# A change to a kernel

A Trainium2 kernel in raw Bass. Each change is traced through the code before it is run; then its result is given, and at the end why.

## The inputs

From the reference program:

~~~python
D_MODEL = 1024
BATCH = 1
SEQ = 512
DEPTH = 1
DEC_BATCH = 1
DEC_SEQ = 64
PAST_LEN = 256
CHUNK = 64
GLA_HEADS = 4
GLA_DK = 64
GLA_DV = 128
GLA_LOWRANK = 16
GLA_TAU = 16.0
GLA_BLOCK = 16
ATT_HEADS = 8
ATT_KV_HEADS = 2
ATT_HD = 64
IDX_HEADS = 4
IDX_DIM = 64
TOPK_MAX = 256
D_FF = 2816
EPS = 1e-6
GLA_QK = GLA_HEADS * GLA_DK
GLA_V = GLA_HEADS * GLA_DV
ATT_Q = ATT_HEADS * ATT_HD
ATT_KV = ATT_KV_HEADS * ATT_HD
MIX_WIDTH = GLA_V + ATT_Q
IN_WIDTH = 2 * GLA_QK + GLA_V + GLA_LOWRANK + GLA_V + ATT_Q + 2 * ATT_KV + IDX_HEADS * IDX_DIM + IDX_DIM + IDX_HEADS
kernel_name = 'hybrid_gla_dsa_macaron_stream_step'
_drawn_inputs = setup_inputs
def setup_inputs(seed: int = 0) -> dict:
    key = jax.random.key(seed)
    ks = iter(jax.random.split(key, 40))
    f32 = jnp.float32
    def nrm(shape, scale):
        return jax.random.normal(next(ks), shape, f32) * scale
    def gain(shape):
        return 1.0 + 0.02 * jax.random.normal(next(ks), shape, f32)
    D = D_MODEL
    return {
        'x_prompt': nrm((BATCH, SEQ, D), 1.0),
        'x_sample': nrm((DEC_BATCH, DEC_SEQ, D), 1.0),
        'c_prompt': nrm((BATCH, D), 1.0),
        'c_sample': nrm((DEC_BATCH, D), 1.0),
        'cache_k': nrm((DEPTH, DEC_BATCH, PAST_LEN, ATT_KV_HEADS, ATT_HD), 1.0),
        'cache_v': nrm((DEPTH, DEC_BATCH, PAST_LEN, ATT_KV_HEADS, ATT_HD), 1.0),
        'cache_idx_k': nrm((DEPTH, DEC_BATCH, PAST_LEN, IDX_DIM), 1.0),
        'state_gla': nrm((DEPTH, DEC_BATCH, GLA_HEADS, GLA_DK, GLA_DV), 0.5),
        'w_ada': nrm((DEPTH, D, 9 * D), 0.5 * D ** -0.5),
        'b_ada': nrm((DEPTH, 9 * D), 0.02),
        'g_ffn1': gain((DEPTH, D)),
        'w1_gate': nrm((DEPTH, D, D_FF), D ** -0.5),
        'w1_up': nrm((DEPTH, D, D_FF), D ** -0.5),
        'w1_down': nrm((DEPTH, D_FF, D), D_FF ** -0.5),
        'g_mix': gain((DEPTH, D)),
        'w_in': nrm((DEPTH, D, IN_WIDTH), D ** -0.5),
        'w_a2': nrm((DEPTH, GLA_LOWRANK, GLA_QK), GLA_LOWRANK ** -0.5),
        'b_a': nrm((DEPTH, GLA_QK), 0.1),
        'g_gla': gain((DEPTH, GLA_DV)),
        'g_q': gain((DEPTH, ATT_HD)),
        'g_k': gain((DEPTH, ATT_HD)),
        'w_out': nrm((DEPTH, MIX_WIDTH, D), MIX_WIDTH ** -0.5),
        'g_ffn2': gain((DEPTH, D)),
        'w2_gate': nrm((DEPTH, D, D_FF), D ** -0.5),
        'w2_up': nrm((DEPTH, D, D_FF), D ** -0.5),
        'w2_down': nrm((DEPTH, D_FF, D), D_FF ** -0.5),
        'g_out': gain((DEPTH, D)),
    }
def setup_inputs(seed=0):
    import zlib
    import numpy as np
    out = dict(_drawn_inputs(seed))
    spreads = {}
    factors = {'cache_k': 23.844,
     'state_gla': 3.783,
     'g_ffn1': 8.0,
     'g_gla': 179.603,
     'g_q': 200.0,
     'g_k': 25.048,
     'g_ffn2': 22.531,
     'g_out': 21.742,
     'cache_v': 8.0,
     'cache_idx_k': 6.005}
    for name, (base, spread) in spreads.items():
        noise = np.random.default_rng([zlib.crc32(name.encode()), seed]).standard_normal(out[name].shape)
        drawn = base * np.exp(spread * noise) if base else spread * noise
        out[name] = __import__('jax').numpy.asarray(drawn.astype(out[name].dtype))
    for name, factor in factors.items():
        out[name] = (out[name] * factor).astype(out[name].dtype)
    return out
~~~

## The kernel

This version passes the check below. Parts that the changes do not touch are left out, as marked.

~~~python
from contextlib import ExitStack
import numpy as np
import concourse.bass as bass
from concourse import mybir
ALU = mybir.AluOpType
ACT = mybir.ActivationFunctionType
F32 = mybir.dt.float32
F32R = mybir.dt.float32r
I32 = mybir.dt.int32
P = 128
D = 1024
KD = D // P
DFF = 2816
NF = DFF // P
NPROMPT = 512
NSAMPLE = 64
T = NPROMPT + NSAMPLE
HALF = T // 2
PAST = 256
LSAMPLE = PAST + NSAMPLE
CREDIT = 2
LAG = 4
SPARE = 2
GLA_HEADS, GLA_DK, GLA_DV, LOWRANK, GBLOCK = 4, 64, 128, 16, 16
# ... lines 25 to 35 left out
NZ = 22
# ... lines 37 to 45 left out
NCONST = sum(w for _, w in CONST_AT.values())
def program(nc, I, O):
    with ExitStack() as ctx:
        at = [-(-nc.sbuf_base // 64) * 64]
        def place(name, shape, dt=F32, offset=None):
            size = 4 * int(np.prod(shape[1:]))
            if offset is None:
                offset = at[0]
                at[0] += -(-size // 32) * 32
            return nc.alloc_sbuf_tensor_at(name, list(shape), dt, offset=offset)
        x = place("x", [P, KD, T])
        mod = place("mod", [P, 9 * KD, 2])
# ... lines 58 to 62 left out
        ones = place("ones", [P, P])
        sumsq = place("sumsq", [P, T])
        rstd = place("rstd", [P, T])
        tmp_a = place("tmp_a", [P, 2, T])
        tmp_b = place("tmp_b", [P, 2, T])
        cond_at = at[0]
        cond_all = place("cond_all", [P, 2, D])
# ... lines 70 to 73 left out
        ada = place("ada", [P, 2, D])
        h_at = at[0]
        h_hi = place("h_hi", [P, KD, T], F32R)
        h_lo = place("h_lo", [P, KD, T], F32R)
        g_at = at[0]
        g_hi = place("g_hi", [P, NF, T], F32R)
        g_lo = place("g_lo", [P, NF, T], F32R)
# ... lines 81 to 90 stand in the diff
        at[0] = g_at
        z = place("z", [P, NZ, T])
        const = place("const", [P, NCONST])
        score = place("score", [P, 4, 512])
# ... lines 95 to 100 left out
        w_a2 = place("w_a2", [LOWRANK, 2 * P])
# ... lines 102 to 110 left out
        after = at[0]
# ... lines 112 to 127 left out
        def c(name, rows=P):
            a, w = CONST_AT[name]
            return const[0:rows, a:a + w]
# ... lines 131 to 137 left out
        acc = ctx.enter_context(nc.psum_tensor("acc", [P, 4, 512], F32))
        aux = ctx.enter_context(nc.psum_tensor("aux", [P, 4, 512], F32))
        def sem(name):
            return ctx.enter_context(nc.semaphore(name))
        def accumulator(b):
            return acc[:, 2 * b:2 * b + 2, 0:HALF]
        def wide(b):
            return aux[:, 2 * b:2 * b + 2, 0:HALF]
        unused_products = aux[:, 2:4, :]
        scaled_x = tmp_a[:, 0, :], tmp_a[:, 1, :], sumsq[:, :]
# ... lines 148 to 156 stand in the diff
        cond_ready, cond_all_ready, start_sum, ada_step, ada_kept = (
            sem(n) for n in ("cond_ready", "cond_all_ready", "start_sum", "ada_step", "ada_kept"))
        mod_ready, shift_ready = sem("mod_ready"), sem("shift_ready")
        consts_ready, sq_ready, sumsq_ready, ss_ready, rms_ready, rstd_ready, scaled, shifted, h_ready = (
            sem(n) for n in ("consts_ready", "sq_ready", "sumsq_ready", "ss_ready", "rms_ready", "rstd_ready",
                             "scaled", "shifted", "h_ready"))
        silu_ready, g_full, g_rounded, g_ready, x_part, x_added, square_made = (
            sem(n) for n in ("silu_ready", "g_full", "g_rounded", "g_ready", "x_part", "x_added", "square_made"))
        z_ready, mix_rounded, mix_ready = sem("z_ready"), sem("mix_rounded"), sem("mix_ready")
        iw_made, iw_ready, logit_made, relu_ready, logit_used = (
            sem(n) for n in ("iw_made", "iw_ready", "logit_made", "relu_ready", "logit_used"))
        top_found, top_taken, tick = sem("top_found"), sem("top_taken"), sem("tick")
        za_made, log_ready, decay_ready, exp_ready, gla_in_ready = (
            sem(n) for n in ("za_made", "log_ready", "decay_ready", "exp_ready", "gla_in_ready"))
        qk_sq, qk_ss, qk_rms, qk_rstd, qk_wide, qk_ready = (
            sem(n) for n in ("qk_sq", "qk_ss", "qk_rms", "qk_rstd", "qk_wide", "qk_ready"))
        v_turned, v_ready = sem("v_turned"), sem("v_ready")
        tok_made, tok_ready, block_ready, attn_made, attn_ready, u_made, s_ready, inter_made, o_ready, s_first = (
            sem(n) for n in ("tok_made", "tok_ready", "block_ready", "attn_made", "attn_ready", "u_made",
                             "s_ready", "inter_made", "o_ready", "s_first"))
        o_within, attn_zero, q_zero, q_apart = sem("o_within"), sem("attn_zero"), sem("q_zero"), sem("q_apart")
        gla_sq, gla_ss, gla_ss_kept, gla_rms, gla_rstd, gla_wide = (
            sem(n) for n in ("gla_sq", "gla_ss", "gla_ss_kept", "gla_rms", "gla_rstd", "gla_wide"))
        s_made, s_biased, p_exp, p_ready, pT_made, pT_ready, pv_made, att_ready = (
            sem(n) for n in ("s_made", "s_biased", "p_exp", "p_ready", "pT_made", "pT_ready", "pv_made",
                             "att_ready"))
        y_ready, y_gained, y_pool_ready = sem("y_ready"), sem("y_gained"), sem("y_pool_ready")
        Y_POOL, Y_VECTOR = (1, 3, 6), (0, 2, 4, 5, 7)
        stored, y_stored = sem("stored"), sem("y_stored")
        act_step, vec_step = sem("act_step"), sem("vec_step")
        FFN1, DOWN1, Z0, WOUT, FFN2, DOWN2 = np.cumsum([0, 2 * NF, 4 * KD, NZ, KD, 2 * NF]).tolist()
# ... lines 188 to 200 left out
        def _(sp):
            def load(u, slot, source, nk=KD):
                sp.wait_ge(split, u + 1)
                sp.dma_start(raw[:, slot, 0:nk, :], source.rearrange("p (k n) -> p k n", k=nk)).then_inc(raw_in[slot], 16)
# ... lines 205 to 211 stand in the diff
                    load(f * 2 + first, 0, w_gate[f])
                    load(f * 2 + (first + 1), 1, w_up[f])
                    if n == 1:
                        load_pair(f)
# ... lines 216 to 218 left out
                with sp.Fori(0, KD // 4) as i:
                    for j in range(2):
                        load_down(i, j)
                        if n == 1:
                            load_pair(i * 2 + (NF + j))
                with sp.Fori(KD // 4, KD // 2) as i:
# ... lines 225 to 250 stand in the diff
                for j in range(2):
                    load(i * 2 + (Z0 + j), j, I["w_in"][i * 2 + j])
                load_pair(i + (NF + KD // 2))
            sp.wait_ge(used, Z0 + CREDIT)
            for dst, name in ((const[:, :], "const"), (small[:, 0:6], "small"), (w_a2[:, :], "w_a2"),
                              (kT_sample[:, 0:PAST], "cache_kT"), (ikT_sample[:, 0:PAST], "cache_ikT"),
                              (v_sample[:, 0:2, :], "cache_v"), (state_in[:, :, :], "state")):
                sp.dma_start(dst, I[name]).then_inc(mixer_in, 16)
            with sp.Fori(2, NZ // 2) as i:
                for j in range(2):
                    load(i * 2 + (Z0 + j), j, I["w_in"][i * 2 + j])
            for j in range(2):
                load(WOUT + j, j, I["w_out"][j])
            sp.wait_ge(v_ready, 2)
            sp.dma_start(O["ikT"], z[0:HD, IK, :]).then_inc(stored, 16)
            sp.dma_start(O["vT"], z[:, AV, :]).then_inc(stored, 16)
            sp.wait_ge(qk_ready, 5)
            sp.dma_start(O["kT"], z[:, AK, :]).then_inc(stored, 16)
            sp.wait_ge(s_ready, NPROMPT // GBLOCK)
            sp.dma_start(O["state_prompt"], state[:, :, (NPROMPT // GBLOCK) % 9, :]).then_inc(stored, 16)
            sp.wait_ge(s_ready, STEPS)
            sp.dma_start(O["state_sample"], state[:, :, (STEPS + 1) % 9, :]).then_inc(stored, 16)
# ... lines 273 to 276 left out
            for k in range(KD):
                if k in Y_POOL:
                    sp.wait_ge(y_pool_ready, Y_POOL.index(k) + 1)
                else:
                    sp.wait_ge(y_ready, Y_VECTOR.index(k) + 1)
                sp.dma_start(O["yT"][:, k, :], y[:, k, :]).then_inc(y_stored, 16)
            sp.wait_ge(y_stored, 16 * KD)
            sp.wait_ge(stored, 16 * 5)
        @block.gpsimd
        def _(pool):
            pool.sem_inc(split, CREDIT)
            pool.memset(ones[:, :], 1.0).then_inc(consts_ready, 1)
# ... lines 289 to 314 left out
            pool.wait_ge(z_ready, NZ + SPARE)
            pool.wait_ge(split, WOUT + 2 + CREDIT)
# ... lines 317 to 319 left out
            for i, (t0, nt, _, _) in enumerate(TILES):
                for half in range(nt // (4 * GBLOCK)):
                    blocks = slice(4 * half, 4 * half + 4)
                    pool.wait_ge(tok_ready, i + 1)
                    if i:
                        pool.wait_ge(u_made, 8 * i - 4 + 4 * half)
                    pool.tensor_tensor(
# ... lines 327 to 329 left out
                        ALU.mult).then_inc(block_ready, 1)
# ... lines 331 to 341 left out
            for n, k in enumerate(Y_POOL):
                pool.wait_ge(y_gained, n + 1)
                pool.tensor_tensor(y[:, k, :], y[:, k, :], rstd[:, :], ALU.mult).then_inc(y_pool_ready, 1)
        @block.scalar
        def _(act):
            steps = [0]
            for s in (z_ready, silu_ready):
                act.sem_inc(s, SPARE)
            def settle(ins):
                steps[0] += 1
                ins.then_inc(act_step, 1)
                act.wait_ge(act_step, steps[0])
            def round_unit(n, u, slot, nk=KD):
                act.wait_ge(raw_in[slot], n)
                act.wait_ge(used, u + 1)
                act.activation(w_hi[:, slot, 0:nk, :], raw[:, slot, 0:nk, :], ACT.Copy).then_inc(rounded, 1)
            def round_next(u, slot, nk=KD):
                round_unit(16 * (u // 2 + 1), u, slot, nk)
            def rms(n):
                for half in range(2):
                    act.wait_ge(ss_ready, 2 * n + half + 1)
                    act.activation(rstd[:, HALF * half:HALF * (half + 1)], aux[:, half, 0:HALF], ACT.Sqrt, bias=eps,
                                   scale=1.0 / D).then_inc(rms_ready, 1)
            def norm(n, shift_at):
                act.preload_act_table(ACT.Sqrt)
                rms(n)
                if n:
# ... lines 369 to 375 stand in the diff
                    act.wait_ge(scaled, KD * n + k + 1)
                    for s, cols in enumerate((slice(0, NPROMPT), slice(NPROMPT, T))):
                        ins = act.activation(h_hi[:, k, cols], scaled_x[k % 3][:, cols], ACT.Identity,
                                             bias=mod[:, shift_at + k, s:s + 1])
                    ins.then_inc(shifted, 1)
            def ffn(n, first, down_first, next_size):
                done = NF * (n - 1)
                def silu(f):
                    act.wait_ge(used, f * 2 + (first + 1 + CREDIT))
                    act.wait_ge(g_full, f + (done + SPARE))
                    act.activation(halves(tmp_a[:, 0, :]), accumulator(0), ACT.Silu).then_inc(silu_ready, 1)
                act.preload_act_table(ACT.Silu)
# ... lines 388 to 397 left out
                    for q in range(8):
                        round_unit(i * 64 + (8 * down_first + 16 * (q // 2) + 32), i * 8 + (down_first + 2 + q), q % 2,
                                   DOWN_PARTS[q % 2][1])
                for q in range(6):
# ... lines 402 to 417 stand in the diff
                for j in range(2):
                    round_unit(i * 16 + (8 * Z0 + 32), i * 2 + (Z0 + 2 + j), j)
                    act.wait_ge(used, i * 2 + (Z0 + j + 1 + CREDIT))
                    act.activation(halves(z[:, bass.ds(i * 2 + j, 1), :].rearrange("p o n -> p (o n)")), accumulator(j),
# ... lines 422 to 425 left out
            act.activation(iw[:, 0:3, :], aux[:, 0, 0:96].rearrange("p (i n) -> p i n", i=3), ACT.Copy,
                           scale=(IDX_HEADS * HD) ** -0.5)
            act.activation(iw[0:NSAMPLE, 3, :], aux[0:NSAMPLE, 0, 96:128], ACT.Copy,
                           scale=(IDX_HEADS * HD) ** -0.5).then_inc(iw_ready, 1)
            for m in range(4 * IDX_HEADS):
# ... lines 431 to 434 left out
                act.activation(tmp_a[0:nq, m % 2, 0:nk], aux[0:nq, 1 + m % 3, 0:nk], ACT.Relu).then_inc(relu_ready, 1)
# ... lines 436 to 457 left out
            act.activation(v_prompt[:, :, :], aux[:, 0, :].rearrange("p (i n) -> p i n", i=4), ACT.Copy).then_inc(v_ready, 1)
            act.activation(v_sample[0:NSAMPLE, 2, :], aux[0:NSAMPLE, 1, 0:P], ACT.Copy).then_inc(v_ready, 1)
# ... lines 460 to 468 left out
            def turned_tile(i):
# ... lines 470 to 476 left out
                act.activation(k_tok[0:nt, :], acc[0:nt, 1, 0:2 * P], ACT.Copy).then_inc(tok_ready, 1)
# ... lines 478 to 484 left out
            def gla_step(n):
# ... lines 486 to 492 left out
                if (b == 6 and i) or n == STEPS + 3:
# ... lines 494 to 496 left out
                    act.activation(rstd[0:4, t0:t0 + nt], acc[0:4, 1, 2 * P:2 * P + nt], ACT.Copy).then_inc(gla_ss_kept, 1)
            def turned(m):
# ... lines 499 to 507 left out
                act.activation(probs_t[:, 0:full, r, 0:nq], src[:, 0:full, 0:nq], ACT.Copy).then_inc(pT_ready, 1)
            def gathered(g):
# ... lines 510 to 513 left out
                act.activation(z[rows, AQ:AQ + 4, t0:t0 + nq],
                               aux[rows, 2, :].rearrange("p (r q) -> p r q", r=4)[:, :, 0:nq], ACT.Copy).then_inc(att_ready, 1)
            turned_tile(0)
            act.preload_act_table(ACT.Exp)
            for r in range(2):
                rows = slice(GLA_DK * r, GLA_DK * (r + 1))
                act.activation(q_half[rows, :, r, :], z[rows, GQ:GQ + 2, :], ACT.Copy).then_inc(q_apart, 1)
            for m in range(SLOTS + 1):
# ... lines 522 to 536 left out
                if m == SLOTS:
                    for k in range(GLA_HEADS):
                        act.wait_ge(gla_in_ready, 2 + 2 * (k + 1))
                        act.activation(h_hi[:, k, :], z[:, GV + k, :], ACT.Copy).then_inc(mix_rounded, 1)
            act.wait_ge(att_ready, len(TILES) * KV_HEADS)
            for k in range(4, KD):
                act.activation(h_hi[:, k, :], z[:, AQ + k - 4, :], ACT.Copy).then_inc(mix_rounded, 1)
# ... lines 544 to 550 left out
            for k in Y_POOL:
                act.activation(y[:, k, :], x[:, k, :], ACT.Copy, scale=gains[:, 3, k:k + 1]).then_inc(y_gained, 1)
        @block.tensor
        def _(pe):
            pe.sem_inc(used, CREDIT)
            def product(u, slot, b, operand_hi, operand_lo, ks, first=True, last=True):
                pe.wait_ge(split, u + (1 + CREDIT))
                for n, k in enumerate(ks):
                    for m, (w, a) in enumerate(((w_hi, operand_hi), (w_hi, operand_lo), (w_lo, operand_hi))):
                        for half in range(2):
                            ins = pe.matmul(acc[:, 2 * b + half, 0:HALF], w[:, slot, n, :],
                                            a[:, k, HALF * half:HALF * (half + 1)],
                                            start=first and n == 0 and m == 0, stop=last and n == len(ks) - 1 and m == 2)
                ins.then_inc(used, 1)
            def product_pair(u, arrived, before):
                pe.wait_ge(split, u + 2 + CREDIT)
                for step in range(KD + LAG):
                    for b, k in ((0, step), (1, step - LAG)):
# ... lines 569 to 571 left out
                            pe.wait_ge(arrived, before + k + 1)
                        for m, (w, a) in enumerate(((w_hi, h_hi), (w_hi, h_lo), (w_lo, h_hi))):
                            for half in range(2):
                                ins = pe.matmul(acc[:, 2 * b + half, 0:HALF], w[:, b, k, :], a[:, k, HALF * half:HALF * (half + 1)],
                                                start=k == 0 and m == 0, stop=k == KD - 1 and m == 2)
# ... lines 577 to 588 stand in the diff
                done = NF * (n - 1)
                def hidden(f):
                    pe.wait_ge(silu_ready, f + (done + SPARE))
                    product(f * 2 + first, 0, 0, h_hi, h_lo, range(KD))
                    pe.wait_ge(g_full, f + (done + SPARE))
                    product(f * 2 + (first + 1), 1, 1, h_hi, h_lo, range(KD))
                pe.wait_ge(silu_ready, done + SPARE)
                pe.wait_ge(g_full, done + SPARE)
# ... lines 597 to 601 left out
                for j in range(2):
                    pe.wait_ge(g_full if j else silu_ready, NF * n + SPARE)
                    for q, (k0, nk) in enumerate(DOWN_PARTS):
                        if j == 0:
                            pe.wait_ge(g_ready, NF * (n - 1) + k0 + nk + SPARE)
                        product(down_first + 4 * j + q, q % 2, j, g_hi, g_lo, range(k0, k0 + nk), q == 0, q == 3)
                with pe.Fori(1, KD // 2) as i:
                    for j in range(2):
                        pe.wait_ge(x_added, i * 2 + (2 * KD * (n - 1) + j - 1 + SPARE))
                        for q, (k0, nk) in enumerate(DOWN_PARTS):
                            product(i * 8 + (down_first + 4 * j + q), q % 2, j, g_hi, g_lo, range(k0, k0 + nk),
# ... lines 613 to 637 stand in the diff
                    pe.wait_ge(z_ready, i * 2 + (j - 1 + SPARE))
                    product(i * 2 + (Z0 + j), j, j, h_hi, h_lo, range(KD))
            pe.wait_ge(x_added, KD + SPARE)
            product_pair(Z0, h_ready, KD)
            z_pair(1)
            pe.wait_ge(z_ready, 4 + SPARE)
            pe.wait_ge(mixer_in, MIXER_LOADS)
            pe.wait_ge(ada_kept, BESIDE + SPARE)
            for n, (t0, nq, _, _) in enumerate(TILES[1:]):
                ins = pe.transpose(aux[0:nq, 0, 32 * n:32 * n + 32], z[0:32, GA, t0:t0 + nq], ident[0:32, 0:32])
            ins.then_inc(iw_made, 1)
            for m in range(4 * IDX_HEADS):
                t0, nq, nk, _ = TILES[1 + m // IDX_HEADS]
                h = m % IDX_HEADS
                rows = slice(HD * (h % 2), HD * (h % 2) + HD)
# ... lines 653 to 667 left out
            pe.wait_ge(z_ready, AV + 1 + SPARE)
# ... lines 669 to 671 left out
            pe.transpose(aux[0:NSAMPLE, 1, 0:P], z[:, AV, NPROMPT:T], ident).then_inc(v_turned, 1)
# ... lines 673 to 813 left out
            pe.wait_ge(z_ready, NZ + SPARE)
# ... lines 815 to 817 left out
            def head_scores(m):
# ... lines 819 to 824 left out
                pe.matmul(aux[0:nq, 0, 0:nk], z[rows, AQ + r, t0:t0 + nq], keys, start=True, stop=True).then_inc(s_made, 1)
# ... lines 826 to 846 left out
            with pe.Fori(1, KD // 2) as i:
                for j in range(2):
                    pe.wait_ge(x_added, i * 2 + (KD + j - 1 + SPARE))
# ... lines 850 to 853 left out
        def _(vec):
            steps = [0]
            for s in (x_added, g_full, g_ready, ada_step, ada_kept, top_taken, sumsq_ready):
                vec.sem_inc(s, SPARE)
            def mark(ins):
                steps[0] += 1
                ins.then_inc(vec_step, 1)
                return steps[0]
            def settle(ins):
                vec.wait_ge(vec_step, mark(ins))
            def modulate(n, scale_at, gate_at):
                wide = gains[:, n, :].rearrange("p (k o) -> p k o", o=1).to_broadcast([P, KD, 2])
                settle(vec.tensor_scalar(scale[:, :, :], mod[:, scale_at:scale_at + KD, :], 1.0, None, ALU.add))
                vec.tensor_tensor(scale[:, :, :], scale[:, :, :], wide, ALU.mult).then_inc(mod_ready, 1)
            def out_gate(gate_at, factor):
                settle(vec.tensor_scalar(gate[:, :, :], mod[:, gate_at:gate_at + KD, :], factor, None, ALU.mult))
            def norm_rstd(n):
                for half in range(2):
                    vec.wait_ge(rms_ready, 2 * n + half + 1)
                    part = rstd[:, HALF * half:HALF * (half + 1)]
                    vec.reciprocal(part, part).then_inc(rstd_ready, 1)
# ... lines 875 to 895 left out
            def pair(p):
                vec.wait_ge(ada_kept, p + SPARE)
                for j in range(2):
                    vec.wait_ge(ada_in[j], p * 16 + 16)
                    for s in range(2):
                        vec.wait_ge(ada_step, p * 4 + (2 * j + s + SPARE))
                        vec.tensor_tensor_reduce(unused_products, halves(ada[:, j, :]), halves(cond_all[:, s, :]), 1.0, 0.0,
                                                 ALU.mult, ALU.add, ada_part[:, 2 * j + s:2 * j + s + 1]).then_inc(ada_step, 1)
                vec.wait_ge(ada_step, p * 4 + (4 + SPARE))
                units = mod[:, bass.ds(p * 2 + 2 * KD, 2), :].rearrange("p u s -> p (u s)")
                vec.tensor_tensor(units, units, ada_part, ALU.add).then_inc(ada_kept, 1)
            def add_out(d, b, count, made, squared, last_chunk=False):
                vec.wait_ge(used, made)
                a = accumulator(b)
                for lo, hi, s, last in ((0, HALF, 0, 0), (HALF, NPROMPT, 0, 0), (NPROMPT, T, 1, 1)):
                    part = a[:, lo // HALF, lo % HALF:lo % HALF + hi - lo]
                    xs = x[:, bass.ds(d, 1), lo:hi].rearrange("p o n -> p (o n)")
                    gs = gate[:, bass.ds(d, 1), s:s + 1].rearrange("p o n -> p (o n)")
                    ins = vec.scalar_tensor_tensor(xs, part, gs, xs, ALU.mult, ALU.add)
                    if last:
                        ins.then_inc(x_added, 1)
                    else:
                        ins.then_inc(x_part, 1)
                vec.wait_ge(x_added, count + (1 + SPARE))
                vec.wait_ge(x_part, count * 2 + 2)
                if last_chunk:
                    for half in range(2):
                        xs = x[:, d, HALF * half:HALF * (half + 1)]
                        vec.tensor_tensor(tmp_b[:, b, HALF * half:HALF * (half + 1)], xs, xs, ALU.mult).then_inc(last_square, 1)
# ... lines 925 to 931 stand in the diff
                settle(vec.memset(sumsq[:, :], 0.0))
            def ffn(n, added):
                down_first = DOWN1 if n == 1 else DOWN2
                done = NF * (n - 1)
                def hidden(f):
                    if n == 1:
                        pair(f)
                    vec.wait_ge(silu_ready, f + (done + 1) + SPARE)
                    vec.wait_ge(used, f * 2 + ((FFN1 if n == 1 else FFN2) + 2 + CREDIT))
                    vec.wait_ge(g_ready, f + done + SPARE)
                    vec.tensor_tensor(halves(tmp_a[:, 1, :]), halves(tmp_a[:, 0, :]), accumulator(1), ALU.mult).then_inc(g_full, 1)
                    vec.wait_ge(g_full, f + (done + 1) + SPARE)
# ... lines 944 to 948 left out
                with vec.Fori(0, NF // 2) as i:
                    for s in range(2):
                        hidden(i * 2 + s)
                if n == 1:
# ... lines 953 to 959 stand in the diff
                with vec.Fori(0, KD // 4) as i:
                    for j in range(2):
                        if n == 1:
                            pair(i * 2 + (NF + j))
                        added_chunk(i, j)
# ... lines 965 to 986 stand in the diff
                vec.wait_ge(shift_ready, n + 1)
                for k in (2 * n, 2 * n + 1):
# ... lines 989 to 1006 stand in the diff
            norm_rstd(1)
            norm(1, 3 * KD)
            with vec.Fori(0, 2) as i:
                pair(i + (NF + KD // 2))
            vec.wait_ge(mixer_in, MIXER_LOADS)
            vec.wait_ge(z_ready, 4 + SPARE)
            mark(vec.tensor_copy(ikT_sample[:, PAST:LSAMPLE], z[:, IK, NPROMPT:T]))
            vec.wait_ge(vec_step, steps[0])
            vec.wait_ge(iw_ready, 1)
            for m in range(4 * IDX_HEADS):
# ... lines 1017 to 1019 left out
                weight = iw[0:nq, n, LOWRANK + h:LOWRANK + h + 1]
                if h == 0:
                    ins = vec.tensor_scalar(score[0:nq, n, 0:nk], tmp_a[0:nq, m % 2, 0:nk], weight, None, ALU.mult)
# ... lines 1023 to 1034 left out
            def top_rounds(start, stop, tiles, before):
                each = len(tiles)
                with vec.Fori(start, stop) as i:
                    for q, n in enumerate(tiles):
                        _, nq, nk, _ = TILES[1 + n]
                        vec.wait_ge(top_taken, i * each + (before - start * each + q) + SPARE)
# ... lines 1041 to 1062 left out
            vec.wait_ge(z_ready, AQ + 4 + SPARE)
            tiles = [AK, AQ, AQ + 1, AQ + 2, AQ + 3]
            for j, n in enumerate(tiles):
                if j == 4:
                    vec.wait_ge(qk_ss, 1)
                vec.tensor_tensor((tmp_a if j % 4 < 2 else tmp_b)[:, j % 2, :], z[:, n, :], z[:, n, :], ALU.mult).then_inc(qk_sq, 1)
# ... lines 1069 to 1074 left out
            for j, n in enumerate(tiles):
# ... lines 1076 to 1078 left out
                vec.scalar_tensor_tensor(halves(z[:, n, :]), halves(z[:, n, :]), gain_k if j == 0 else gain_q8,
                                         wide(j % 2), ALU.mult, ALU.mult).then_inc(qk_ready, 1)
# ... lines 1081 to 1083 left out
            vec.wait_ge(z_ready, GV + SPARE)
            for j in range(2):
# ... lines 1086 to 1088 left out
                vec.tensor_tensor(z[:, GK + j, :], z[:, GK + j, :], exp_end[:, j, :], ALU.mult).then_inc(gla_in_ready, 1)
# ... lines 1090 to 1093 left out
            vec.wait_ge(top_taken, 4 * rounds_s + 3 * (rounds_p - rounds_s) + SPARE)
# ... lines 1095 to 1130 left out
            def tile_squares(i):
                t0, nt, _, _ = TILES[i]
                vec.wait_ge(o_ready, i + 1)
                vec.tensor_tensor(q_half[:, :, :, t0:t0 + nt].rearrange("p j r n -> p (j r) n"), z[:, GV:GV + 4, t0:t0 + nt],
                                  z[:, GV:GV + 4, t0:t0 + nt], ALU.mult).then_inc(gla_sq, 1)
            def gla_finish(h):
                vec.wait_ge(gla_wide, h + 1)
                vec.wait_ge(z_ready, NZ + SPARE)
                vec.scalar_tensor_tensor(halves(z[:, GV + h, :]), halves(z[:, GV + h, :]), gain_gla,
                                         accumulator(h % 2), ALU.mult, ALU.mult).then_inc(gla_in_ready, 1)
                vec.wait_ge(gla_in_ready, 2 + 2 * h + 1)
                vec.tensor_tensor(z[:, GV + h, :], z[:, GV + h, :], z[:, GR + h, :], ALU.mult).then_inc(gla_in_ready, 1)
            def scaled_probs(m):
# ... lines 1144 to 1147 left out
                vec.tensor_scalar(tmp_a[0:nq, m % 2, 0:nk], tmp_a[0:nq, m % 2, 0:nk], stats[0:nq, m % 2, 3:4], None,
                                  ALU.mult).then_inc(p_ready, 1)
# ... lines 1150 to 1162 left out
            for m in range(SLOTS + 1):
                if m:
                    scaled_probs(m - 1)
                if m < SLOTS:
# ... lines 1167 to 1171 left out
                    settle(vec.tensor_tensor_reduce(tmp_a[0:nq, m % 2, 0:nk], aux[0:nq, 0, 0:nk], tmp_b[0:nq, m % 2, 0:nk],
                                                    1.0, TAKEN, ALU.add, ALU.max, stats[0:nq, m % 2, 0:1]))
                    vec.tensor_scalar(stats[0:nq, m % 2, 1:2], stats[0:nq, m % 2, 0:1], -1.0, None, ALU.mult).then_inc(s_biased, 1)
# ... lines 1175 to 1178 left out
                if m == NORM_SLOT + 1:
                    vec.wait_ge(gla_rms, 1)
                    settle(vec.reciprocal(rstd[0:4, :], rstd[0:4, :]))
# ... lines 1182 to 1185 left out
            for k in range(KD):
                source = z[:, GV + k, :] if k < 4 else z[:, AQ + k - 4, :]
                vec.wait_ge(mix_rounded, k + 1)
                vec.tensor_tensor(h_lo[:, k, :], source, h_hi[:, k, :].bitcast(F32), ALU.subtract).then_inc(mix_ready, 1)
# ... lines 1190 to 1196 stand in the diff
                    mixed_chunk(i, j)
            for j in range(2):
                mixed_chunk(KD // 2 - 1, j, j == 1)
            modulate(2, 7 * KD, None)
            norm_rstd(2)
# ... lines 1202 to 1204 left out
            norm_rstd(3)
            vec.wait_ge(rstd_ready, 8)
            for k in Y_VECTOR:
                vec.scalar_tensor_tensor(y[:, k, :], x[:, k, :], gains[:, 3, k:k + 1], rstd[:, :], ALU.mult, ALU.mult).then_inc(y_ready, 1)
def constants():
    p = np.arange(P)
    out = np.zeros((P, NCONST), np.float32)
    def put(name, value, rows=P):
        a, w = CONST_AT[name]
        out[0:rows, a:a + w] = np.asarray(value, np.float32).reshape(rows, w)
    put("ident", np.eye(P))
    put("causal", (p[:, None] // GBLOCK == p[None, :] // GBLOCK) & (p[:, None] <= p[None, :]))
    put("block", p[:, None] // GBLOCK == np.arange(8)[None, :])
    put("carry", np.tile(np.arange(T) % GBLOCK != 0, (P, 1)))
    put("dist", np.abs(np.arange(512)[None, :] - 384 - p[:, None]))
    row = np.arange(10)
    tile = np.arange(5)
# ... lines 1222 to 1224 left out
    head = np.arange(4)
    own = np.broadcast_to(head[None, :, None] == head[None, None, :], (P, 4, 4))
    put("gla_sum", own)
    put("gla_spread", own.transpose(2, 1, 0), 4)
# ... lines 1229 to 1235 stand in the diff
}
OUTPUTS = {"yT": (P, KD, T), "kT": (P, T), "vT": (P, T), "ikT": (HD, T), "state_prompt": (P, 2, GLA_DV),
           "state_sample": (P, 2, GLA_DV)}
def laid_out(v):
    v = {n: np.asarray(a) for n, a in v.items()}
    def units(w):
        k, n = w.shape
        return w.reshape(k // P, P, n // P, P).transpose(2, 1, 0, 3).reshape(n // P, P, k)
    def by_partition(a):
        return a.reshape(-1, P).T
    out = {}
    x = np.concatenate([v["x_prompt"][0], v["x_sample"][0]])
    out["x"] = x.T.reshape(KD, P, T).transpose(1, 0, 2)
    c = np.stack([v["c_prompt"][0], v["c_sample"][0]])
    out["cond"] = c.T.reshape(KD, P, 2).transpose(1, 0, 2)
    out["cond_row"] = c.reshape(1, 2 * D)
    out["b_ada"] = np.repeat(by_partition(v["b_ada"][0])[:, :, None], 2, axis=2)
    out["gains"] = np.stack([by_partition(v[n][0]) for n in ("g_ffn1", "g_mix", "g_ffn2", "g_out")], axis=1)
    b_a = by_partition(v["b_a"][0])
# ... lines 1255 to 1262 stand in the diff
    padding = np.zeros((D, P - LOWRANK - IDX_HEADS), np.float32)
    out["w_in"] = units(np.concatenate([iq, ik, ik, ga, iw, padding, ak, av, paired, gq, gk, gv, gr], axis=1))
    out["w_a2"] = v["w_a2"][0]
    w_out = v["w_out"][0]
    att = w_out[512:].reshape(KV_HEADS, PER_KV, HD, D).transpose(1, 0, 2, 3).reshape(512, D)
    out["w_out"] = units(np.concatenate([w_out[:512], att]))
    for n in ("w1_gate", "w1_up", "w1_down", "w2_gate", "w2_up", "w2_down"):
        out[n] = units(v[n][0])
    out["cache_kT"] = v["cache_k"][0, 0].reshape(PAST, P).T
    ik_past = v["cache_idx_k"][0, 0].T
    out["cache_ikT"] = np.concatenate([ik_past, ik_past])
    out["cache_v"] = v["cache_v"][0, 0].reshape(2, P, P).transpose(1, 0, 2)
    out["state"] = v["state_gla"][0, 0].reshape(2, P, GLA_DV).transpose(1, 0, 2)
    return {n: np.ascontiguousarray(out[n]) for n in INPUTS}
def kernel(**inputs):
# ... lines 1278 to 1281 left out
    made = {n: nc.dram_tensor(f"{n}_out", shape, F32, kind="ExternalOutput").ap() for n, shape in OUTPUTS.items()}
# ... lines 1283 to 1292 left out
~~~

## The check

Each version is built for the chip and then run in the instruction-level simulator with its race detector on. The run must end, and the outputs must be finite and agree with the reference within bounds. A version can fail by a data race, a semaphore race, a deadlock, NaN or inf, wrong values, a read of memory that it has not written, or a refusal by the build. The simulator fills memory that was never written with NaN and refuses most reads of bytes that still belong to an earlier tile.

## Change 1, to the kernel above

~~~diff
--- before.py
+++ after.py
@@ -81,10 +81,9 @@
         end = at[0]
         assert end <= nc.sbuf_usable_end
         at[0] = g_at
-        ada_units = place("ada_units", [P, KD, KD, P])
-        ada_rows = place("ada_rows", [P, KD, D])
-        start_dump = place("start_dump", [P, 2, D])
-        start_part = place("start_part", [P, KD, 2])
+        ada_units = place("ada_units", [P, KD // 2, KD, 4 * P])
+        start_row = place("start_row", [P, 2, 4 * P])
+        start_ident = place("start_ident", [2, 2])
         cond = place("cond", [P, KD, 2])
         scond = place("scond", [P, KD, 2])
         assert at[0] <= end
@@ -148,9 +147,8 @@
         def halves(ap):
             return ap.rearrange("p (a n) -> p a n", a=2)
         small_in, x_in, mixer_in = sem("small_in"), sem("x_in"), sem("mixer_in")
-        units_in = [sem(f"units_in{n}") for n in range(KD // 2)]
-        rows_in = [sem(f"rows_in{n}") for n in range(KD // 2)]
-        cond_in, start_step, sq_used, last_square = (sem(n) for n in ("cond_in", "start_step", "sq_used", "last_square"))
+        units_in = [sem(f"units_in{n}") for n in range(KD)]
+        cond_in, row_made, row_kept, last_square = (sem(n) for n in ("cond_in", "row_made", "row_kept", "last_square"))
         raw_in = [sem(f"raw_in{n}") for n in range(2)]
         ada_in = [sem(f"ada_in{n}") for n in range(2)]
         rounded, split, used = sem("rounded"), sem("split"), sem("used")
@@ -205,7 +203,7 @@
             def load_pair(p):
                 for j in range(2):
                     sp.wait_ge(ada_step, p * 4 + (2 * j - 2 + SPARE))
-                    sp.dma_start(ada[:, j, :], I["w_ada_rows"][p * 2 + (KD + j)]).then_inc(ada_in[j], 16)
+                    sp.dma_start(ada[:, j, :], I["w_ada_rows"][p * 2 + j]).then_inc(ada_in[j], 16)
             def load_ffn(n, first, down_first):
                 w_gate, w_up, w_down = I[f"w{n}_gate"], I[f"w{n}_up"], I[f"w{n}_down"]
                 with sp.Fori(1 if n == 1 else 0, NF) as f:
@@ -225,26 +223,21 @@
                     for j in range(2):
                         load_down(i, j)
             sp.dma_start(cond[:, :, :], I["cond"]).then_inc(cond_in, 16)
-            sp.dma_start(cond_all[:, :, :].rearrange("p s k -> p (s k)"), I["cond_row"].to_broadcast([P, 2 * D])).then_inc(cond_in, 16)
-            def load_rows(n):
-                sp.dma_start(ada_rows[:, 2 * n:2 * n + 2, :], I["w_ada_rows"][2 * n:2 * n + 2].rearrange("m p k -> p m k")
-                             ).then_inc(rows_in[n], 16)
             def load_units(n):
-                sp.dma_start(ada_units[:, 2 * n:2 * n + 2, :, :],
-                             I["w_ada_units"][:, 2 * n:2 * n + 2, :].rearrange("p m (k n) -> p m k n", k=KD)
-                             ).then_inc(units_in[n], 16)
-            load_rows(0)
+                for half in range(2):
+                    ks = slice(KD // 2 * half, KD // 2 * (half + 1))
+                    sp.dma_start(ada_units[:, n, ks, :], I["w_ada_units"][n][:, ks, :]).then_inc(units_in[2 * n + half], 16)
+            sp.dma_start(start_ident[:, :], I["const"][0:2, 0:2]).then_inc(small_in, 16)
             sp.dma_start(x[:, :, :], I["x"]).then_inc(x_in, 16)
             load_units(0)
             sp.dma_start(mod[:, :, :], I["b_ada"]).then_inc(small_in, 16)
             sp.dma_start(gains[:, :, :], I["gains"]).then_inc(small_in, 16)
             for n in (1, 2):
-                load_rows(n)
                 load_units(n)
             load(FFN1, 0, I["w1_gate"][0])
             load(FFN1 + 1, 1, I["w1_up"][0])
-            load_rows(3)
             load_units(3)
+            sp.dma_start(cond_all[:, :, :].rearrange("p s k -> p (s k)"), I["cond_row"].to_broadcast([P, 2 * D])).then_inc(cond_in, 16)
             load_pair(0)
             load_ffn(1, FFN1, DOWN1)
             with sp.Fori(0, 2) as i:
@@ -369,7 +362,9 @@
                     act.wait_ge(mod_ready, n)
                 for k in range(KD):
                     if n == 0 and k % 2 == 0:
-                        if k == 6:
+                        act.wait_ge(row_made, k // 2 + 1)
+                        act.activation(start_row[0:2, k // 2 % 2, :], aux[0:2, 2 + k // 2 % 2, :], ACT.Copy).then_inc(row_kept, 1)
+                        if k == 4:
                             for s in range(2):
                                 round_next(s, s)
                         act.wait_ge(shift_ready, k // 2 + 1)
@@ -402,16 +397,22 @@
                     round_next(down_first + 4 * KD - 6 + q, q % 2, DOWN_PARTS[q % 2][1])
                 for s in range(2 if next_size else 0):
                     round_next(down_first + 4 * KD + s, s, next_size)
-            act.wait_ge(cond_in, 32)
+            act.wait_ge(cond_in, 16)
             act.activation(scond[:, :, :], cond[:, :, :], ACT.Silu).then_inc(cond_ready, 1)
-            act.activation(cond_all[:, :, :], cond_all[:, :, :], ACT.Silu).then_inc(cond_all_ready, 1)
             act.wait_ge(consts_ready, 2)
             for k in range(KD):
                 act.wait_ge(x_in, 16)
                 if k >= 2:
-                    act.wait_ge(sq_used, k - 1)
-                act.activation(tmp_b[:, k % 2, :], x[:, k, :], ACT.Square).then_inc(sq_ready, 1)
+                    act.wait_ge(sumsq_ready, k - 1 + SPARE)
+                if k < KD - 1:
+                    act.activation(tmp_b[:, k % 2, :], x[:, k, :], ACT.Square).then_inc(sq_ready, 1)
+                else:
+                    for half in range(2):
+                        cols = slice(HALF * half, HALF * (half + 1))
+                        act.activation(tmp_b[:, 1, cols], x[:, k, cols], ACT.Square).then_inc(last_square, 1)
             norm(0, 0)
+            act.wait_ge(cond_in, 32)
+            act.activation(cond_all[:, :, :], cond_all[:, :, :], ACT.Silu).then_inc(cond_all_ready, 1)
             ffn(1, FFN1, DOWN1, KD)
             norm(1, 3 * KD)
             def z_pair(i, function=ACT.Copy):
@@ -577,12 +578,12 @@
                         if k == KD - 1:
                             ins.then_inc(used, 1)
             def mean_square(n):
-                pe.wait_ge(sumsq_ready, (KD - 1) * n + SPARE)
+                pe.wait_ge(sumsq_ready, (KD - 1) * (n + 1) + SPARE)
                 for half in range(2):
                     pe.matmul(aux[:, half, 0:HALF], ones[:, :], sumsq[:, HALF * half:HALF * (half + 1)],
                               start=True, stop=False)
                 for half in range(2):
-                    pe.wait_ge(last_square, 2 * n - 1 + half)
+                    pe.wait_ge(last_square, 2 * n + 1 + half)
                     pe.matmul(aux[:, half, 0:HALF], ones[:, :], tmp_b[:, 1, HALF * half:HALF * (half + 1)],
                               start=False, stop=True).then_inc(ss_ready, 1)
             def ffn(n, first, down_first):
@@ -613,25 +614,27 @@
                                     q == 0, q == 3)
                 mean_square(2 * n - 1)
             pe.wait_ge(consts_ready, 2)
-            for k in range(KD):
-                pe.wait_ge(sq_ready, k + 1)
-                for half in range(2):
-                    ins = pe.matmul(aux[:, half, 0:HALF], ones[:, :], tmp_b[:, k % 2, HALF * half:HALF * (half + 1)],
-                                    start=(k == 0), stop=(k == KD - 1))
-                    if k == KD - 1:
-                        ins.then_inc(ss_ready, 1)
-                if k < KD - 1:
-                    ins.then_inc(sq_used, 1)
+            def start_columns(n):
+                pe.wait_ge(row_kept, n + 1)
+                pe.wait_ge(small_in, 48)
+                for u in range(4):
+                    ins = pe.transpose(acc[:, n, 2 * u:2 * u + 2], start_row[0:2, n % 2, P * u:P * u + P], start_ident[:, :])
+                ins.then_inc(start_sum, 1)
             pe.wait_ge(cond_ready, 1)
             for n in range(KD // 2):
-                pe.wait_ge(units_in[n], 16)
                 if n >= 2:
-                    pe.wait_ge(shift_ready, n - 1)
-                for u in range(2):
-                    for k in range(KD):
-                        ins = pe.matmul(aux[:, 2 + n % 2, 2 * u:2 * u + 2], ada_units[:, 2 * n + u, k, :], scond[:, k, :],
-                                        start=(k == 0), stop=(k == KD - 1))
-                ins.then_inc(start_sum, 1)
+                    pe.wait_ge(row_kept, n - 1)
+                for k in range(KD):
+                    if k % (KD // 2) == 0:
+                        pe.wait_ge(units_in[2 * n + k // (KD // 2)], 16)
+                    ins = pe.matmul(aux[0:2, 2 + n % 2, :], scond[:, k, :], ada_units[:, n, k, :],
+                                    start=(k == 0), stop=(k == KD - 1))
+                ins.then_inc(row_made, 1)
+                if n == 0:
+                    mean_square(0)
+                else:
+                    start_columns(n - 1)
+            start_columns(KD // 2 - 1)
             ffn(1, FFN1, DOWN1)
             def z_pair(i):
                 for j in range(2):
@@ -925,7 +928,7 @@
                     return
                 xs = x[:, bass.ds(d, 1), :].rearrange("p o n -> p (o n)")
                 vec.tensor_tensor(tmp_b[:, b, :], xs, xs, ALU.mult).then_inc(square_made, 1)
-                vec.wait_ge(square_made, squared + 1)
+                vec.wait_ge(square_made, squared - (KD - 1) + 1)
                 vec.wait_ge(sumsq_ready, squared + SPARE)
                 vec.tensor_tensor(sumsq[:, :], sumsq[:, :], tmp_b[:, b, :], ALU.add).then_inc(sumsq_ready, 1)
             def zero_sumsq():
@@ -953,7 +956,7 @@
                     vec.wait_ge(ada_kept, NF + SPARE)
                 out_gate(2 * KD if n == 1 else 8 * KD, 0.5)
                 zero_sumsq()
-                squared = 0 if n == 1 else 2 * (KD - 1)
+                squared = KD - 1 if n == 1 else 3 * (KD - 1)
                 def added_chunk(i, j, last=False):
                     add_out(i * 2 + j, j, i * 2 + (added + j), i * 8 + (down_first + 4 * j + 4 + CREDIT),
                             i * 2 + (squared + j), last)
@@ -965,22 +968,14 @@
                 for i in range(KD // 4, KD // 2):
                     for j in range(2):
                         added_chunk(i, j, i == KD // 2 - 1 and j == 1)
-            def start_unit(u):
-                vec.wait_ge(rows_in[u // 2], 16)
-                for s in range(2):
-                    if u:
-                        vec.wait_ge(start_step, 2 * u + s - 1)
-                    vec.tensor_tensor_reduce(start_dump[:, s, :], ada_rows[:, u, :], cond_all[:, s, :],
-                                             1.0, 0.0, ALU.mult, ALU.add, start_part[:, u, s:s + 1]).then_inc(start_step, 1)
             def start_mod(n):
                 units = slice(2 * n, 2 * n + 2)
                 scales = slice(KD + 2 * n, KD + 2 * n + 2)
-                vec.wait_ge(start_step, 4 * n + 4)
-                vec.wait_ge(small_in, 32)
-                added = mark(vec.tensor_tensor(mod[:, scales, :], mod[:, scales, :], start_part[:, units, :], ALU.add))
                 vec.wait_ge(start_sum, n + 1)
+                added = mark(vec.tensor_tensor(mod[:, scales, :], mod[:, scales, :],
+                                               acc[:, n, 0:4].rearrange("p (u s) -> p u s", s=2), ALU.add))
                 vec.tensor_tensor(mod[:, units, :], mod[:, units, :],
-                                  aux[:, 2 + n % 2, 0:4].rearrange("p (u s) -> p u s", s=2), ALU.add).then_inc(shift_ready, 1)
+                                  acc[:, n, 4:8].rearrange("p (u s) -> p u s", s=2), ALU.add).then_inc(shift_ready, 1)
                 vec.wait_ge(vec_step, added)
                 wide = gains[:, 0, units].rearrange("p (k o) -> p k o", o=1).to_broadcast([P, 2, 2])
                 settle(vec.scalar_tensor_tensor(scale[:, units, :], mod[:, scales, :], 1.0, wide, ALU.add, ALU.mult))
@@ -989,18 +984,17 @@
                     scaled_tile(0, k)
                 for k in (2 * n, 2 * n + 1):
                     low_tile(0, k, 0)
+            settle(vec.memset(sumsq[:, :], 0.0))
+            for k in range(KD - 1):
+                vec.wait_ge(sq_ready, k + 1)
+                if k:
+                    vec.wait_ge(sumsq_ready, k + SPARE)
+                vec.tensor_tensor(sumsq[:, :], sumsq[:, :], tmp_b[:, k % 2, :], ALU.add).then_inc(sumsq_ready, 1)
+            norm_rstd(0)
+            vec.wait_ge(small_in, 48)
+            for n in range(KD // 2):
+                start_mod(n)
             vec.wait_ge(cond_all_ready, 1)
-            for u in range(4):
-                start_unit(u)
-            norm_rstd(0)
-            start_mod(0)
-            for u in range(4, 6):
-                start_unit(u)
-            start_mod(1)
-            start_mod(2)
-            for u in range(6, 8):
-                start_unit(u)
-            start_mod(3)
             ffn(1, 0)
             vec.wait_ge(ada_kept, NF + KD // 2 + SPARE)
             modulate(1, 4 * KD, None)
@@ -1190,7 +1184,7 @@
             out_gate(5 * KD, 1.0)
             zero_sumsq()
             def mixed_chunk(i, j, last=False):
-                add_out(i * 2 + j, j, i * 2 + (KD + j), i * 2 + (WOUT + j + 1 + CREDIT), i * 2 + (KD - 1 + j),
+                add_out(i * 2 + j, j, i * 2 + (KD + j), i * 2 + (WOUT + j + 1 + CREDIT), i * 2 + (2 * (KD - 1) + j),
                         last)
             with vec.Fori(0, KD // 2 - 1) as i:
                 for j in range(2):
@@ -1229,7 +1223,7 @@
     return out
 INPUTS = {
     "x": (P, KD, T), "cond": (P, KD, 2), "cond_row": (1, 2 * D), "b_ada": (P, 9 * KD, 2), "gains": (P, 4, KD), "small": (P, 6), "const": (P, NCONST),
-    "w_ada_units": (P, KD, D), "w_ada_rows": (8 * KD, P, D), "w_in": (NZ, P, D), "w_a2": (LOWRANK, 2 * P),
+    "w_ada_units": (KD // 2, P, KD, 4 * P), "w_ada_rows": (7 * KD, P, D), "w_in": (NZ, P, D), "w_a2": (LOWRANK, 2 * P),
     "w_out": (KD, P, D), "w1_gate": (NF, P, D), "w1_up": (NF, P, D), "w1_down": (KD, P, DFF),
     "w2_gate": (NF, P, D), "w2_up": (NF, P, D), "w2_down": (KD, P, DFF),
     "cache_kT": (P, PAST), "cache_ikT": (P, PAST), "cache_v": (P, 2, P), "state": (P, 2, GLA_DV),
@@ -1255,8 +1249,9 @@
     out["small"] = np.stack([np.tile(v["g_q"][0], 2), np.tile(v["g_k"][0], 2), v["g_gla"][0],
                              np.zeros(P, np.float32), b_a[:, 0], b_a[:, 1]], axis=1)
     out["const"] = constants()
-    out["w_ada_units"] = units(v["w_ada"][0][:, :KD * P]).transpose(1, 0, 2)
-    out["w_ada_rows"] = v["w_ada"][0].T.reshape(9 * KD, P, D)[KD:]
+    shift, sc = (v["w_ada"][0][:, D * n:D * n + D].reshape(KD, P, KD // 2, 2 * P) for n in range(2))
+    out["w_ada_units"] = np.concatenate([sc, shift], axis=3).transpose(2, 1, 0, 3)
+    out["w_ada_rows"] = v["w_ada"][0].T.reshape(9 * KD, P, D)[2 * KD:]
     sizes = (256, 256, 512, LOWRANK, 512, 512, 128, 128, 256, 64, 4)
     gq, gk, gv, ga, gr, aq, ak, av, iq, ik, iw = np.split(v["w_in"][0], np.cumsum(sizes)[:-1], axis=1)
     paired = aq.reshape(D, KV_HEADS, PER_KV, HD).transpose(0, 2, 1, 3).reshape(D, HEADS * HD)
~~~

### Trace

1. Hunks in order.
- Placement: `ada_units` becomes [P,4,8,512]; `start_row` and `start_ident` are added; `ada_rows`, `start_dump` and `start_part` go.
- Semaphores: eight `units_in`; `row_made` and `row_kept` are new; `rows_in`, `start_step` and `sq_used` go.
- `load_pair` index: `p * 2 + j`.
- SP start: `cond` stays first, `cond_all` moves to the end (both on `cond_in`), half unit loads, and a third `small_in` load.
- ACT norm: copies a row from aux bank 2 or 3 into `start_row`; rounding moves from k=6 to k=4.
- ACT start: waits `cond_in` 16, later 32; the last square is split over `last_square`.
- PE: `mean_square` thresholds; row matmuls into aux 2/3; transposes into acc bank n.
- Vector: `square_made` offset, `squared` bases, `start_mod` reading acc, square sums on Vector.
- Host: new layouts for `w_ada_units` and `w_ada_rows`.

2. Space. The old start block held 32 KiB units + 32 KiB rows + 8 KiB dump. The new one holds 4·8·512·4 = 65536 bytes + 4096 + a few bytes. It is smaller, so `assert at[0] <= end` is no tighter.

3. Layout. `shift, sc` are the first and second D columns, cut per n into 256 columns. `np.concatenate([sc, shift], axis=3).transpose(2, 1, 0, 3)` gives [n, p, k, 512], with scale first. Transposes u=0,1 therefore fill acc columns 0:4 with scales, and u=2,3 fill 4:8 with shifts. `start_mod` reads 0:4 for scales and 4:8 for units, which agrees. Rows now start at 2·KD, and `pair` writes `mod` from 2·KD with row `p * 2 + j`, also agreeing.

4. Operands. The row matmul has stationary [128,2], moving [128,512] and output [2,512] in one 2 KiB bank, within the Trainium skill's PSUM limit. The transpose takes [2,128] with a [2,2] identity and gives [128,2]. `start_ident` comes from `I["const"][0:2, 0:2]`; whether "ident" sits at column 0 is in the left-out `CONST_AT`.

5. Square sums. ACT at k≥2 waits `sumsq_ready` k−1+SPARE: k=2 waits 3, after the add of tile 0 from slot 0; k=7 waits 8, after the add of tile 5 from slot 1. Seven adds reach 9, and `mean_square(0)` waits 7·1+2 = 9, then `last_square` 1 and 2. Later, `ffn` 1 has `squared` = 7, so its first wait is 9 and its end is 16; `mean_square(1)` waits 16. The mix base 14 and the second FFN base 21 follow. `square_made` counts only loop squares, so subtracting 7 agrees.

6. Could the row pipeline deadlock? PE makes row 0 and runs `mean_square(0)`, then makes row 1, and `start_columns(0)` waits `row_kept` 1. ACT supplies it after rms and `row_made` 1. Vector then adds, `shift_ready` becomes 1, and ACT continues to k=2. Row 2 waits `row_kept` 1; row 3 waits 2. `start_columns(3)` waits 4, supplied at k=6 after `row_made` 4. No cycle appears. `start_row` slot 0 is rewritten after `row_made` 3, which PE reaches after the transposes of `start_columns(0)`.

7. Does `cond_in` still separate its two loads? `sp.dma_start(cond[:, :, :], I["cond"]).then_inc(cond_in, 16)` is first on SP, and the `cond_all` DMA adds another 16 to the same semaphore. The old wait was 32, the total. The new first wait is `act.wait_ge(cond_in, 16)`, followed by a Silu that reads `cond`.
SP's waits between the two DMAs are inside `load(FFN1, ...)` and `load(FFN1 + 1, ...)`: `split` ≥ 1 and ≥ 2. `pool.sem_inc(split, CREDIT)` gives 2 at the start, so neither depends on ACT. `load_units` and the other starts have no wait. SP may therefore issue `cond_all` before ACT has passed its wait, with `cond` still in flight.

8. Does the queue order them? The Trainium skill's DMA page says completion is not FIFO per issuing engine, and that with two DMAs in flight on one semaphore an intermediate value does not tell whose bytes landed. Some of `cond_all`'s sixteen increments can thus fill up 16 while part of `cond` is missing. The neighbouring code avoids this: `units_in` has one semaphore per half, `small_in` is waited at its total 48, and `raw_in` loads are gated by `split`. `cond_in` 16 out of an ungated 32 is a wait that different increments can meet. This one stays open.

9. Are the acc columns safe from the first FFN product? Vector's `start_mod(3)` reads acc bank 3. If the first FFN pair uses `product_pair` (its call is in left-out lines 597 to 601), b=0 writes banks 0 and 1 from step 0. It waits `split` 4, whose roundings ACT does at k=4, after `shift_ready` 2; bank 0 and 1 reads are then done.
b=1 first writes banks 2 and 3 at step 4, behind at most `h_ready` 5 from the printed wait. That is `low_tile(0, 4)` in `start_mod(2)`, which precedes `start_mod(3)` in Vector order. The read of bank 3 would have nothing ordering it before the `start` matmul. This is a second fault, a data race, resting on the unseen call.

10. Remaining places. aux 2:4 as `unused_products` is written after `cond_all_ready`, which ACT gives after `norm(0)` and so after all row copies. `mod` and `gains` reads follow `small_in` 48. Scaled tiles reuse `sumsq` only after `norm_rstd(0)`, which follows its matmuls. These close.

11. Weighing. The earliest fault is the partial wait on `cond_in`, fully visible in printed lines and met at ACT's start wait, before any acc bank is used. The bank 3 overlap comes later and depends on a hidden call. The forecast is a semaphore race on `cond_in`, with a data race on acc bank 3 as the alternative.

Verdict before the run: it fails with a semaphore race (chance of passing: 10 in 100).

### Result

The version failed with a semaphore race.

~~~text
SemaphoreRace: SP (I-123) increments semaphore 111:cond_in from 16 to 32 and is not ordered after Activation (I-946)'s wait for it >= 16, which can be met by SP (I-106) (incremented it to 16) and also by this update: on hardware the wait may pass after either.
~~~

## Trying a fix

Steps 7 and 8 found it: I-123, likely the `cond_all` load, can meet I-946's wait for `cond_in` 16 that I-106, likely the `cond` load, should meet. The second load needs its own semaphore. Step 9's likely bank 3 overlap is mended too, by moving the columns to `aux`.

~~~diff
--- before.py
+++ after.py
@@ -150,4 +150,5 @@
         units_in = [sem(f"units_in{n}") for n in range(KD)]
         cond_in, row_made, row_kept, last_square = (sem(n) for n in ("cond_in", "row_made", "row_kept", "last_square"))
+        cond_all_in = sem("cond_all_in")
         raw_in = [sem(f"raw_in{n}") for n in range(2)]
         ada_in = [sem(f"ada_in{n}") for n in range(2)]
@@ -238,5 +239,5 @@
             load(FFN1 + 1, 1, I["w1_up"][0])
             load_units(3)
-            sp.dma_start(cond_all[:, :, :].rearrange("p s k -> p (s k)"), I["cond_row"].to_broadcast([P, 2 * D])).then_inc(cond_in, 16)
+            sp.dma_start(cond_all[:, :, :].rearrange("p s k -> p (s k)"), I["cond_row"].to_broadcast([P, 2 * D])).then_inc(cond_all_in, 16)
             load_pair(0)
             load_ffn(1, FFN1, DOWN1)
@@ -412,5 +413,5 @@
                         act.activation(tmp_b[:, 1, cols], x[:, k, cols], ACT.Square).then_inc(last_square, 1)
             norm(0, 0)
-            act.wait_ge(cond_in, 32)
+            act.wait_ge(cond_all_in, 16)
             act.activation(cond_all[:, :, :], cond_all[:, :, :], ACT.Silu).then_inc(cond_all_ready, 1)
             ffn(1, FFN1, DOWN1, KD)
@@ -619,5 +620,5 @@
                 pe.wait_ge(small_in, 48)
                 for u in range(4):
-                    ins = pe.transpose(acc[:, n, 2 * u:2 * u + 2], start_row[0:2, n % 2, P * u:P * u + P], start_ident[:, :])
+                    ins = pe.transpose(aux[:, n % 2, HALF + 2 * u:HALF + 2 * u + 2], start_row[0:2, n % 2, P * u:P * u + P], start_ident[:, :])
                 ins.then_inc(start_sum, 1)
             pe.wait_ge(cond_ready, 1)
@@ -974,7 +975,7 @@
                 vec.wait_ge(start_sum, n + 1)
                 added = mark(vec.tensor_tensor(mod[:, scales, :], mod[:, scales, :],
-                                               acc[:, n, 0:4].rearrange("p (u s) -> p u s", s=2), ALU.add))
+                                               aux[:, n % 2, HALF:HALF + 4].rearrange("p (u s) -> p u s", s=2), ALU.add))
                 vec.tensor_tensor(mod[:, units, :], mod[:, units, :],
-                                  acc[:, n, 4:8].rearrange("p (u s) -> p u s", s=2), ALU.add).then_inc(shift_ready, 1)
+                                  aux[:, n % 2, HALF + 4:HALF + 8].rearrange("p (u s) -> p u s", s=2), ALU.add).then_inc(shift_ready, 1)
                 vec.wait_ge(vec_step, added)
                 wide = gains[:, 0, units].rearrange("p (k o) -> p k o", o=1).to_broadcast([P, 2, 2])
~~~

Each condition load now has its own semaphore and a wait at its full 16. The columns leave `acc`; banks 0 and 1 of `aux` are free once `row_kept` 1 follows `rms(0)`. Column group n+2 waits `row_kept` n+3, which follows `shift_ready` n+2 and so the old reads. The risks are one more semaphore and left-out lines that use `aux` or the identity; they weigh less than the closed faults. Chance of passing: 80 in 100.

The patched version passed the check.

The run confirms that the patched version builds and passes the check in the simulator; it was not run on a chip. The separate semaphore cures the reported race without adding a wait. The move to `aux` gives up only the change's placement in `acc`. That hunk guesses at the left-out `product_pair` call and was not tested alone, so neither the bank 3 overlap nor its mending is proven.

## Why change 1 failed

A partial total on a semaphore that two DMAs in flight share does not say whose data landed; the message and the Trainium skill's DMA page both rest on this. Before the change the only wait was for the total, which needs both loads. A chip could compute Silu on partly landed `cond`: many loads lie between the two, but no wait excludes it, and how often it would happen is not known.

The trace in hindsight. Steps 7 and 8 decided the case and hold: a wait for 16 out of an ungated 32, with the `split` waits met by the initial credit of 2.

Step 9's read of `acc` bank 3 in `start_mod(3)` against the first FFN product was not run to a report and rests on an unseen `product_pair` call, so it stays likely only. The patched version does not have it: the transposes and reads use `aux[:, n % 2, ...]` from column `HALF`, ordered by the `row_kept` waits already there.

Step 4 left the column of "ident" open. The patched version loads `start_ident` by the same printed line and its outputs agree, which settles it for the simulator.

To carry over. When a change splits one wait for the total of two DMAs into an early partial wait and a later full one, check that the second DMA is issued only after the early wait has passed, or only after a wait for the first DMA's full count; otherwise give each load its own semaphore.
